# A change to a kernel

A Trainium2 kernel in raw Bass. Each change is traced through the code before it is run; then its result is given, and at the end why.

## The inputs

From the reference program:

~~~python
D_MODEL = 1024
BATCH = 1
SEQ = 1024
DEPTH = 2
N_MEM = 256
EPS = 1e-6
CHUNK = 64
CONV_W = 4
GLA_HEADS = 4
GLA_DK = 64
GLA_DV = 128
GLA_KEY = GLA_HEADS * GLA_DK
GLA_VAL = GLA_HEADS * GLA_DV
GLA_GATE_RANK = 16
GLA_GATE_NORM = 16.0
LRU_WIDTH = D_MODEL // 2
LRU_BLOCKS = 4
LRU_BLOCK = LRU_WIDTH // LRU_BLOCKS
LRU_C = 8.0
AB_IN = 2 * GLA_KEY + 2 * GLA_VAL + GLA_GATE_RANK + 2 * LRU_WIDTH
AB_MIX = GLA_VAL + LRU_WIDTH
GDN_HEADS = 8
GDN_DK = 128
GDN_DV = 128
GDN_KEY = GDN_HEADS * GDN_DK
GDN_VAL = GDN_HEADS * GDN_DV
GDN_CONV_CH = 2 * GDN_KEY + GDN_VAL
GDN_IN = GDN_CONV_CH + GDN_VAL + 2 * GDN_HEADS
XA_HEADS = 4
XA_DH = D_MODEL // XA_HEADS
D_FF = 4 * D_MODEL
N_EVEN = (DEPTH + 1) // 2
N_ODD = DEPTH // 2
kernel_name = "hybrid_gla_rglru_gdn_memxattn_block"
F32 = jnp.float32
~~~

The reference program's inputs, by name, type and shape:

~~~text
x: float32 [1, 1024, 1024]
mem: float32 [1, 256, 1024]
mix_pre_g: float32 [2, 1024]
mix_post_g: float32 [2, 1024]
ab_w_in: float32 [1, 1024, 2576]
gla_gk_w2: float32 [1, 16, 256]
gla_gk_b: float32 [1, 256]
gla_norm_g: float32 [1, 128]
lru_conv_w: float32 [1, 4, 512]
lru_conv_b: float32 [1, 512]
lru_w_a: float32 [1, 4, 128, 128]
lru_b_a: float32 [1, 512]
lru_w_x: float32 [1, 4, 128, 128]
lru_b_x: float32 [1, 512]
lru_lambda: float32 [1, 512]
ab_w_out: float32 [1, 1024, 1024]
gdn_w_in: float32 [1, 1024, 4112]
gdn_conv_w: float32 [1, 4, 3072]
gdn_a_log: float32 [1, 8]
gdn_dt_bias: float32 [1, 8]
gdn_norm_g: float32 [1, 128]
gdn_w_out: float32 [1, 1024, 1024]
xa_pre_g: float32 [2, 1024]
xa_mem_g: float32 [2, 1024]
xa_post_g: float32 [2, 1024]
xa_w_q: float32 [2, 1024, 1024]
xa_w_kv: float32 [2, 1024, 2048]
xa_w_o: float32 [2, 1024, 1024]
mlp_pre_g: float32 [2, 1024]
mlp_post_g: float32 [2, 1024]
mlp_w1: float32 [2, 1024, 4096]
mlp_w2: float32 [2, 4096, 1024]
~~~

## The kernel

This version passes the check below. Parts that the changes do not touch are left out, as marked.

~~~python
from contextlib import ExitStack
import concourse.bass as bass
from concourse import mybir
F32 = mybir.dt.float32
F32R = mybir.dt.float32r
U8 = mybir.dt.uint8
ALU = mybir.AluOpType
ACT = mybir.ActivationFunctionType
AX_X = mybir.AxisListType.X
ds = bass.ds
P = 128
D = 1024
SEQ = 1024
KT = D // P
HALF = 512
N_MEM = 256
CH = 128
NCH = SEQ // CH
LEVELS = 7
# ... lines 20 to 24 left out
GDN_H = 8
# ... lines 26 to 29 left out
           ("mlp_pre_g", 16), ("mlp_post_g", 16), ("lru_conv_w", 16), ("lru_conv_b", 4), ("lru_b_a", 4),
           ("lru_b_x", 4), ("lru_lambda", 4), ("gla_gk_b", 2), ("gla_norm_g", 1), ("gdn_conv_w", 96),
           ("gdn_norm_g", 1), ("gdn_dt_bias", 8), ("gdn_a_log", 8))
COL = {name: sum(k for _, k in VECTORS[:n]) for n, (name, _) in enumerate(VECTORS)}
N_COL = sum(k for _, k in VECTORS)
# ... lines 35 to 41 stand in the diff
    def at(self, name, i=0):
        return (i + self.AHEAD) * len(self.names) + (self.names.index(name) + 1)
# ... lines 44 to 52 stand in the diff
    def __call__(self, ins):
        ins.then_inc(self.sem, 1)
        self.k += 1
        self.eng.wait_ge(self.sem, self.base + self.k)
    def loop(self, n, per, body):
        base, self.k = self.base + self.k, 0
        with self.eng.Fori(0, n) as i:
            self.base = i * per + base if per else base
            body(i)
            assert self.k == per, (self.k, per)
        self.base, self.k = base + n * per, 0
class Plan:
    def __init__(self):
        self.banks, self.need = [], []
        self.slot, self.prev, self.nth, self.after, self.lag = [], [], [], [], []
        self.at, self.by_hand = {}, set()
        self.ring, self.last, self.held, self.count = 0, {}, {}, {}
# ... lines 70 to 81 left out
        self.last[bank] = len(self.banks)
        self.banks.append((bank,))
        return len(self.banks) - 1
    def block(self, slot, lag=1):
        n = len(self.slot)
        self.slot.append(slot)
        self.prev.append(self.held.get(slot))
        self.held[slot] = n
        self.count[slot] = self.count.get(slot, 0) + 1
        self.nth.append(self.count[slot])
# ... lines 92 to 97 left out
def schedule():
    plan = Plan()
    def here(name):
        plan.at[name] = (len(plan.slot), len(plan.banks))
# ... lines 102 to 143 left out
def build(nc, xT, memT, wstream, lru_w, gk_w2, pvec_in, consts_in, masks_in, outT):
    plan = schedule()
    NB = len(plan.slot)
    base = (nc.sbuf_base + 63) // 64 * 64
    with ExitStack() as ctx:
# ... lines 149 to 152 left out
        UNIT = SEQ * 4
# ... lines 154 to 158 left out
        whi = [place(f"whi{s}", at, [P, D], F32R) for s, at in enumerate(at_slot)]
        wraw = [place(f"wraw{s}", at + UNIT, [P, D], F32) for s, at in enumerate(at_slot)]
        wlo = [place(f"wlo{s}", at + UNIT, [P, D], F32R) for s, at in enumerate(at_slot)]
# ... lines 162 to 189 left out
        def out_of(u):
            return bank(plan.banks[u][0], len(plan.banks[u]))
        E = [slice(e * HALF, (e + 1) * HALF) for e in range(2)]
# ... lines 193 to 207 left out
        w_split = sem("w_split")
        unit_done = sem("unit_done")
# ... lines 210 to 255 left out
        ppe = [Steps(sem(f"gdn_prep_pe{g}"), "kt qt grow g vt z qk " + " ".join(f"q{n} t{n} x{n}" for n in inv))
               for g in range(2)]
        fpe = [Steps(sem(f"gdn_fin_pe{g}"), "ks vn su o") for g in range(2)]
        ope = [Steps(sem(f"gdn_out_pe{g}"), "ot") for g in range(2)]
        pact = [Steps(sem(f"gdn_prep_act{g}"), "kc eg E rk gt sq " + " ".join(f"q{n} t{n}" for n in inv) + " zd")
                for g in range(2)]
        fact = [Steps(sem(f"gdn_fin_act{g}"), "vn osq") for g in range(2)]
        oact = [Steps(sem(f"gdn_out_act{g}"), "ro hi") for g in range(2)]
        ppool = [Steps(sem(f"gdn_prep_pool{g}"), "LT qg kd") for g in range(2)]
        pdve = [Steps(sem(f"gdn_prep_dve{g}"), "m sc mn vb z at " + " ".join(f"z{n}" for n in inv)) for g in range(2)]
        fdve = [Steps(sem(f"gdn_fin_dve{g}"), "r st sv s ss") for g in range(2)]
        odve = [Steps(sem(f"gdn_out_dve{g}"), "o2 res lo") for g in range(2)]
# ... lines 268 to 332 left out
        def _(sp):
            def load(n, arrived=None):
                s = plan.slot[n]
                if plan.prev[n] is not None:
                    sp.wait_ge(unit_done, plan.after[plan.prev[n]] + 1)
# ... lines 338 to 341 left out
            for layer in range(2):
                n1 = plan.at[f"mlp{layer}.1"][0]
                for n in range(n, n1):
                    if n == plan.at["out0"][0] + 3:
                        sp.wait_ge(gqd.sem, gqd.at("q", NCH - 1))
                    if n == plan.at["out1"][0] + 3:
                        sp.wait_ge(fpe[1].sem, fpe[1].at("o", NCH - 1))
                    load(n)
                per_u = plan.at[f"mlp{layer}.2"][1] - plan.at[f"mlp{layer}.1"][1]
                with sp.Fori(0, MLP_G - 1) as g:
                    for k in range(2 * MLP_T):
                        s = plan.slot[n1 + k]
                        sp.wait_ge(unit_done, per_u * g + (plan.after[plan.prev[n1 + k]] + 1))
# ... lines 355 to 357 left out
            for e in range(2):
                for t in range(KT):
                    sp.wait_ge(h_new, 80 + 8 * e + t + 1)
                    sp.dma_start(outT[:, t, E[e]], hh(t, e)).then_inc(out_done, 16)
            sp.wait_ge(out_done, 16 * 2 * KT)
        @block.gpsimd
        def _(pool):
# ... lines 365 to 377 left out
            def split_lo(n):
                s = plan.slot[n]
                pool.wait_ge(w_hi, n + 1)
                nc.gpsimd.tensor_tensor(wlo[s][:], wraw[s][:], whi[s][:].bitcast(F32), ALU.subtract).then_inc(w_split, 1)
# ... lines 382 to 395 left out
            def gdn(p, g):
                pool.wait_ge(pact[g].sem, pact[g].at("E", p))
                ppool[g].done(nc.gpsimd.tensor_tensor(hd(5, g), hd(6, g), every(tri, 4), ALU.mult), "LT")
                pool.wait_ge(fpe[g].sem, fpe[g].at("o", p - 1))
                ppool[g].done(nc.gpsimd.tensor_tensor(un(18, g), un(4, g), un(0, g), ALU.mult), "qg")
                pool.wait_ge(pact[g].sem, pact[g].at("kc", p))
                ppool[g].done(nc.gpsimd.tensor_tensor(hd(17, g), hd(7, g), over(last_column(6, g), P), ALU.mult), "kd")
# ... lines 403 to 413 left out
            pool.wait_ge(w_split, ng + 2)
# ... lines 415 to 432 left out
        def _(eng):
# ... lines 434 to 438 left out
            def split_hi(n, arrived=0):
                assert n == count["split"], n
                count["split"] += 1
                s = plan.slot[n]
                eng.wait_ge(w_in[s], arrived + 16 * plan.nth[n])
                A(whi[s][:], wraw[s][:], ACT.Copy).then_inc(w_hi, 1)
# ... lines 445 to 469 left out
            def epilogue(u, t, e):
                splits(u)
                eng.wait_ge(unit_done, u + 1)
                square(out_of(u), e, t == 0)
                A(uh(t, e), out_of(u), ACT.Copy).then_inc(evac, 1)
# ... lines 475 to 525 left out
            def mixer_out(layer):
# ... lines 527 to 537 left out
                for k in range(2 * KT):
                    splits(u + k)
                    eng.wait_ge(unit_done, u + k + 1)
                    A(kv[:, k, :], out_of(u + k)[:, 0:N_MEM], ACT.Copy).then_inc(evac, 1)
# ... lines 542 to 552 left out
            def attention(layer):
# ... lines 554 to 567 left out
                def result(i):
                    h, e = HEADS[i]
                    eng.wait_ge(unit_done, u + (12 if e == 0 else 16))
                    eng.wait_ge(xa_o, k8 + i + 1)
                    A(act[:, 2 * h:2 * h + 2, 0, E[e]], work[:, 2 * h:2 * h + 2, E[e]], ACT.Copy).then_inc(hi_ready, 1)
# ... lines 573 to 609 left out
            def hidden(u, k, h0, g=0, per=0):
# ... lines 611 to 613 left out
                A(hid[:, t, 0, E[e]], hidf[:, t, 1, E[e]], ACT.Copy).then_inc(hid_hi, 1)
# ... lines 615 to 661 left out
            def mixer0():
                ua, ub = plan.at["mix0a"][1], plan.at["mix0b"][1]
                R, I = (lambda t: lin[:, t * SEQ:(t + 1) * SEQ]), (lambda t: lin[:, (4 + t) * SEQ:(5 + t) * SEQ])
                def evacuate(u, out, func, **kw):
                    eng.wait_ge(unit_done, u + 1)
                    A(out, out_of(u), func, **kw).then_inc(evac, 1)
# ... lines 668 to 720 left out
                    eng.wait_ge(gstate.sem, gstate.at("S", c - 1))
# ... lines 722 to 746 left out
                for c in range(NCH):
                    if c == NCH - 1:
                        eng.wait_ge(unit_done, ug + NCH)
# ... lines 750 to 767 left out
                    if c >= 5:
                        split_hi(plan.at["out0"][0] + c - 5)
# ... lines 770 to 777 left out
                split_hi(plan.at["out0"][0] + 3)
                eng.wait_ge(act_ready, 2 * KT)
            def mixer1():
# ... lines 781 to 788 left out
                def body(h, i=0):
# ... lines 790 to 797 left out
                        splits(u + 1, 16 * i)
                    silu(0, 0, 0)
                    if h:
                        splits(u + 2, 16 * i)
                    silu(1, 1, 0)
# ... lines 803 to 809 stand in the diff
                    A(unit(2), unit(8), ACT.Silu).then_inc(z_used, 1)
                    eng.wait_ge(z_used, i + (h + 2))
                    store(3, i + h, 0)
                for u in range(u0 - 4, u0 + 2):
                    splits(u)
# ... lines 815 to 818 left out
                A(beta, ba[:, :, 0:GDN_H], ACT.Sigmoid).then_inc(ba_sig, 1)
# ... lines 820 to 825 left out
                link.loop(GDN_H - 3, 0, lambda i: body(2, i))
                count["split"] += 4 * (GDN_H - 4)
                body(7)
                def in_dram(kind):
                    done = 16 + 32 * GDN_H
# ... lines 831 to 834 left out
                def loads(g, p):
                    eng.wait_ge(pdve[g].sem, pdve[g].at("at", p - 1))
                    eng.wait_ge(ppool[g].sem, ppool[g].at("qg", p - 1))
                    eng.wait_ge(fpe[g].sem, fpe[g].at("ks", p - 1))
                    for kind in (1, 0, 2):
                        load(kind, g, p)
                def key_squares(g, p):
                    eng.wait_ge(pdve[g].sem, pdve[g].at("sc", p - 1))
                    eng.wait_ge(ppe[g].sem, ppe[g].at("kt", p))
# ... lines 844 to 846 left out
                    eng.wait_ge(ppool[g].sem, ppool[g].at("kd", p - 1))
                    pact[g].done(A(un(7, g), gb(g, 1), ACT.Copy), "kc", p)
                def query_squares(g, p):
                    eng.wait_ge(fdve[g].sem, fdve[g].at("sv", p - 1))
# ... lines 851 to 854 left out
                    pact[g].done(last, "sq")
                def norms(g, p):
                    link(A(gs[g]["rk"], gs[g]["rk"], ACT.Ln, bias=eps_col))
                    pact[g].done(A(gs[g]["rk"], gs[g]["rk"], ACT.Exp, scale=-0.5), "rk")
                def state_decay(g, p):
                    eng.wait_ge(fdve[g].sem, fdve[g].at("sv", p - 1))
                    eng.wait_ge(ppool[g].sem, ppool[g].at("qg", p - 1))
                    eng.wait_ge(pdve[g].sem, pdve[g].at("m", p))
                    pact[g].done(A(un(4, g), gb(g, 0), ACT.Exp), "eg")
                def decay(g, p):
                    pact[g].done(A(un(6, g), un(6, g), ACT.Exp), "E")
                def token_decay(g, p):
                    pact[g].done(A(gs[g]["egt"], gs[g]["g"], ACT.Exp), "gt")
                def new_values(g, c):
                    eng.wait_ge(fpe[g].sem, fpe[g].at("vn", c))
                    fact[g].done(A(un(16, g), gb(g, 3), ACT.Copy), "vn")
                def output_squares(g, c):
                    eng.wait_ge(fpe[g].sem, fpe[g].at("o", c))
# ... lines 873 to 875 left out
                    fact[g].done(last, "osq")
                def output_rms(g, c):
                    eng.wait_ge(fdve[g].sem, fdve[g].at("ss", c))
                    link(A(gs[g]["ro"], gs[g]["oss"], ACT.Ln))
                    oact[g].done(A(gs[g]["ro"], gs[g]["ro"], ACT.Exp, scale=-0.5), "ro")
                def result_hi(g, c):
                    eng.wait_ge(odve[g].sem, odve[g].at("res", c))
                    met()
                    oact[g].done(A(act[:, 4 * g:4 * g + 4, 0, ds(c * CH, CH)], hd(19, g), ACT.Copy), "hi")
                def level(g, p, n):
                    eng.wait_ge(ppe[g].sem, ppe[g].at(f"q{n}", p))
                    if n == LEVELS - 2:
# ... lines 888 to 890 left out
                    pact[g].done(copy, f"q{n}")
                    eng.wait_ge(ppe[g].sem, ppe[g].at(f"t{n}", p))
                    pact[g].done(A(Xc[:, 2 * g:2 * g + 2, :], gb(g, 2)[:, 0:2 * P].rearrange("p (m n) -> p m n", m=2),
                                   ACT.Copy), f"t{n}")
                def diagonal(g, p):
                    for r, at in T64:
                        copy = A(heads(13)[r, 4 * g:4 * g + 4, at], Zc[r, 4 * g:4 * g + 4, :], ACT.Copy)
                    pact[g].done(copy, "zd")
                def slot(inverse, old, fin, prep):
                    if fin:
                        load(3, *fin)
# ... lines 902 to 909 left out
                    if fin:
                        new_values(*fin)
# ... lines 912 to 919 left out
                    if inverse and not (isinstance(inverse[1], int) and inverse[1] == NCH - 1):
# ... lines 921 to 925 left out
                        result_hi(*old)
                    if fin:
                        output_squares(*fin)
                    if inverse:
                        level(*inverse, 5)
# ... lines 931 to 953 stand in the diff
                eng.dma_start(hres[:, t, :], xT[:, t, :]).then_inc(x_tile_in[t], 16)
            eng.dma_start(unit(10), lru_w).then_inc(lruw_in, 16)
            eng.dma_start(small[0:16, 0:256], gk_w2).then_inc(lruw_in, 16)
            eng.dma_start(unit(14, 2), masks_in.rearrange("p m n -> p (m n)")).then_inc(mask_in, 16)
            eng.wait_ge(const_in, 32)
            eng.wait_ge(cols_set, 2)
            for n in range(3):
                split_hi(n)
# ... lines 962 to 974 left out
        def _(eng):
            V = nc.vector
            TT, TS, STT = V.tensor_tensor, V.tensor_scalar, V.scalar_tensor_tensor
            link = Chain(eng, dve_chain)
            count = {"sq": 0, "adds": 0, "normed": 0, "split": 0}
            def met():
                eng.sem_inc(dve_waits, 1)
            def split_lo(n, before=0):
                assert n == count["split"], n
                count["split"] += 1
                s = plan.slot[n]
                eng.wait_ge(w_hi, before + (n + 1))
                TT(wlo[s][:], wraw[s][:], whi[s][:].bitcast(F32), ALU.subtract).then_inc(w_split, 1)
            def splits(u, before=0):
                for n in plan.splits(u):
                    if n >= count["split"]:
                        split_lo(n, before)
# ... lines 992 to 1003 left out
            def chain(b, e, post, k0, pre, pre_k0, before):
# ... lines 1005 to 1010 left out
                def lo(t):
# ... lines 1012 to 1039 left out
            def convolve(x, out, w, bias, done):
# ... lines 1041 to 1044 left out
                for back in (1, 2, 3):
                    ins = STT(out=out[:, back:], in0=x[:, 0:SEQ - back], scalar=w(3 - back), in1=out[:, back:],
# ... lines 1047 to 1049 left out
                ins.then_inc(done, 1)
# ... lines 1051 to 1117 left out
            def attention(layer):
# ... lines 1119 to 1124 left out
                def query(k):
# ... lines 1126 to 1128 left out
                    eng.wait_ge(unit_done, u + k + 1)
# ... lines 1130 to 1141 left out
                def output(i):
                    h, e = HEADS[i]
                    eng.wait_ge(xa_v, k8 + i + 1)
                    V.tensor_copy(work[:, 2 * h:2 * h + 2, E[e]], ps[:, 6:8, :]).then_inc(xa_o, 1)
                done = [0]
                def result_lo(i):
                    h, e = HEADS[i]
                    done[0] += 1
                    eng.wait_ge(hi_ready, READY[f"xo{layer}"] + done[0])
                    TT(act[:, 2 * h:2 * h + 2, 1, E[e]], work[:, 2 * h:2 * h + 2, E[e]],
                       act[:, 2 * h:2 * h + 2, 0, E[e]].bitcast(F32), ALU.subtract).then_inc(act_ready, 1)
# ... lines 1153 to 1213 left out
            def mlp(layer):
                b = 3 * layer + 1
                h0 = 8 * MLP_G * layer
                def scaled(u, k, g=0, per=0):
                    t, e = k % 4, k // 4
                    eng.wait_ge(unit_done, per * g + (u + k + 1))
# ... lines 1220 to 1226 left out
                def total(u, k, g=0, per=0, first=False):
                    t, e = k % 8, k // 8
                    eng.wait_ge(unit_done, per * g + (u + 8 + k + 1))
                    if first:
                        V.tensor_copy(uh(t, e), out_of(u + 8 + k)).then_inc(evac, 1)
                    else:
                        TT(uh(t, e), uh(t, e), out_of(u + 8 + k), ALU.add).then_inc(evac, 1)
# ... lines 1234 to 1309 left out
            def mixer0():
# ... lines 1311 to 1317 left out
                def evacuate(u, out, factor=1.0):
                    eng.wait_ge(unit_done, u + 1)
# ... lines 1320 to 1407 left out
                def state(c):
                    eng.wait_ge(gfin.sem, gfin.at("s", c))
                    for h in range(GLA_H):
                        par, hp = h % 2, h // 2
                        rows = slice(64 * par, 64 * par + 64)
                        s = gla["S"][rows, h, :]
                        last = STT(out=s, in0=s, scalar=gla["decay"][c % 4][rows, hp, :],
                                   in1=bank(5)[rows, W2 + hp * P:W2 + (hp + 1) * P], op0=ALU.mult, op1=ALU.add)
                    gstate.done(last, "S")
                def gate(c):
                    t, e = c // 2, c % 2
                    eng.wait_ge(unit_done, ug + c + 1)
# ... lines 1420 to 1429 left out
                for c in range(NCH):
# ... lines 1431 to 1434 left out
                    if c:
                        state(c - 1)
# ... lines 1437 to 1441 left out
                count["split"] = plan.at["out0"][0] + 3
# ... lines 1443 to 1457 left out
                eng.wait_ge(w_split, plan.at["out0"][0] + 3)
                split_lo(plan.at["out0"][0] + 3)
            def mixer1():
                u, u0 = plan.at["mix1"][1], plan.at["mix1b"][1]
                def fresh(k):
                    splits(u + k)
                    eng.wait_ge(unit_done, u + k + 1)
                    TT(uh((0, 1, 10, 8)[k % 4], k // 4), out_of(u + k), uh(RSTD, k // 4), ALU.mult).then_inc(evac, 1)
# ... lines 1466 to 1477 left out
                def scaled(u, out, i=0):
                    splits(u, 4 * i)
                    eng.wait_ge(unit_done, 4 * i + (u + 1))
                    TT(out, out_of(u), unit(RSTD), ALU.mult).then_inc(evac, 1)
                def body(h, i=0):
# ... lines 1483 to 1488 stand in the diff
                            continue
                        src = unit(k % 2)
                        if h:
                            scaled(u + k, src, i)
                            eng.wait_ge(evac, 4 * i + (u + k + 1))
                        elif k == 2:
# ... lines 1495 to 1517 left out
                link.loop(GDN_H - 3, 9, lambda i: body(2, i))
                count["split"] += 4 * (GDN_H - 4)
                body(7)
                eng.wait_ge(silu_done, 3 * GDN_H + 3)
# ... lines 1522 to 1532 left out
                def scalars(g, p):
                    return V.tensor_copy(small[:, 200 + 48 * g:208 + 48 * g].rearrange("p (f h) -> p f h", f=2),
                                         small[:, 0:128].rearrange("p (f n) -> p f n", f=2)[:, :, ds(p * GDN_H + 4 * g, 4)])
                def differences(g, p):
                    on_pool(ppool[g], "kd", p - 1)
                    on_pe(ppe[g], "grow", p)
                    link(TT(hd(6, g), over(gs[g]["g"], CH), heads_of(gb(g, 0)), ALU.subtract))
                    pdve[g].done(STT(out=un(6, g), in0=un(6, g), scalar=-1.0, in1=un(6, g), op0=ALU.mult, op1=ALU.min), "m")
                def identity(g, p):
                    on_act(pact[g], "zd", p - 1)
                    link(V.tensor_copy(Zc[:, 4 * g:4 * g + 4, :], every(own, 4)))
                def factors(g, p):
                    on_act(pact[g], "gt", p)
# ... lines 1546 to 1568 left out
                def level(g, p, n):
# ... lines 1570 to 1585 left out
                    pdve[g].done(copy, f"z{n}")
                def rhs(g, c):
                    on_pe(fpe[g], "ks", c)
# ... lines 1589 to 1591 left out
                    fdve[g].done(last, "r")
                def next_scalars(g, c):
                    fdve[g].done(scalars(g, c if isinstance(c, int) and c == NCH - 1 else c + 1), "st")
                def kept_scalars(g, c):
                    TS(gs[g]["eq"], gs[g]["sq"], EPS * P, EPS * EPS * P, ALU.mult, ALU.add)
                    fdve[g].done(V.tensor_copy(gs[g]["egs"], last_column(4, g)), "sv")
                def state(g, c):
                    on_pe(fpe[g], "o", c)
                    for k in range(4):
                        s = hd(15, g)[:, k, :]
                        last = STT(out=s, in0=s, scalar=gs[g]["egs"][:, k:k + 1], in1=gb(g, 0)[:, k * P:(k + 1) * P],
                                   op0=ALU.mult, op1=ALU.add)
                    fdve[g].done(last, "s")
                def output_squares(g, c):
                    on_act(fact[g], "osq", c)
                    fdve[g].done(STT(out=gs[g]["oss"], in0=gs[g]["oss"], scalar=1.0 / P, in1=gs[g]["eq"], op0=ALU.mult,
                                     op1=ALU.add), "ss")
                def output_scaled(g, c):
                    on_act(oact[g], "ro", c)
                    odve[g].done(TT(hd(19, g), heads_of(gb(g, 3)), over(gs[g]["ro"], P), ALU.mult), "o2")
                def result(g, c):
                    on_pe(ope[g], "ot", c)
                    eng.wait_ge(loaded[g][3], 16 * c + 16)
                    odve[g].done(STT(out=un(19, g), in0=gb(g, 3), scalar=col("gdn_norm_g"), in1=un(3, g), op0=ALU.mult,
                                     op1=ALU.mult), "res")
                def result_lo(g, c):
                    on_act(oact[g], "hi", c)
                    odve[g].done(TT(act[:, 4 * g:4 * g + 4, 1, ds(c * CH, CH)], hd(19, g),
                                    act[:, 4 * g:4 * g + 4, 0, ds(c * CH, CH)].bitcast(F32), ALU.subtract), "lo")
                def slot(inverse, old, fin, prep):
# ... lines 1622 to 1637 left out
                    if inverse:
                        level(*inverse, 3)
                    if old:
                        result(*old)
                    if prep:
# ... lines 1643 to 1649 stand in the diff
                        kept_scalars(*inverse)
                    if prep:
                        seed(*prep)
                    if inverse:
                        level(*inverse, 5)
                    if fin:
# ... lines 1656 to 1678 stand in the diff
            for n in range(3):
                split_lo(n)
            first_lo()
            eng.wait_ge(mask_in, 16)
            link(V.tensor_copy(masks[:], unit(14, 2).rearrange("p (m n) -> p m n", n=P)))
# ... lines 1684 to 1692 left out
        def _(eng):
            mm, tr = nc.tensor.matmul, nc.tensor.transpose
# ... lines 1695 to 1697 left out
            def of_act(kt, hl, e):
                return act[:, kt, hl, E[e]]
            def of_hid(kt, hl, e):
                return hid[:, kt, hl, E[e]]
            def of_mem(kt, hl, e):
                return memhl[:, hl, kt * N_MEM:(kt + 1) * N_MEM]
            def units(pairs, e, rhs=of_act, kts=KT, first=0, width=HALF, ready=None, after=None, i=0, di=0):
                for kt in range(kts):
                    if ready:
                        eng.wait_ge(*ready(kt))
                    for n, u in pairs:
                        if kt == 0:
                            eng.wait_ge(w_split, 2 * MLP_T * i + (n + 1))
                            if plan.need[u] >= 0:
                                eng.wait_ge(evac, di * i + (plan.need[u] + 1))
                        s, at = plan.slot[n], first + kt * P
                        for hl, xp in ((0, 0), (0, 1), (1, 0)):
                            last = mm(out_of(u)[:, 0:width], (wlo if hl else whi)[s][:, at:at + P], rhs(kt, xp, e),
                                      start=kt == hl == xp == 0, stop=kt == kts - 1 and hl == 1)
                        if kt == kts - 1:
                            last.then_inc(unit_done, 1)
                    if after and kt in after:
                        after[kt]()
            def both_halves(n, u, i=0):
                eng.wait_ge(w_split, 4 * i + (n + 1))
                if plan.need[u] >= 0:
                    eng.wait_ge(evac, 4 * i + (plan.need[u] + 1))
                s = plan.slot[n]
                for kt in range(KT):
                    for hl, xp in ((0, 0), (0, 1), (1, 0)):
                        for e in range(2):
                            last = mm(out_of(u)[:, E[e]], (wlo if hl else whi)[s][:, kt * P:(kt + 1) * P],
                                      act[:, kt, xp, E[e]], start=kt == hl == xp == 0, stop=kt == KT - 1 and hl == 1)
                last.then_inc(unit_done, 1)
            def first_pair(n, u):
                eng.wait_ge(w_split, n + 2)
                for kt in range(KT):
                    eng.wait_ge(act_ready, kt + 1)
                    for j in range(2):
# ... lines 1737 to 1742 left out
                        if kt == KT - 1:
                            last.then_inc(unit_done, 1)
# ... lines 1745 to 1749 left out
            def stat(b, which):
                e = int(which in (POST_B, PRE_B))
                eng.wait_ge(sq_used, added(b, which))
                mm(bank(4 + e), ones, uh(SSQ, e), start=True, stop=True).then_inc(stat_done, 1)
            def mem_stat_(layer):
                eng.wait_ge(mem_ssq, layer + 1)
                mm(bank(7)[:, 0:N_MEM], ones, small[:, 0:N_MEM], start=True, stop=True).then_inc(mem_stat, 1)
# ... lines 1757 to 1783 left out
            def output_stat(c):
                eng.wait_ge(o_sq, c + 1)
                mm(bank(6), ones, sq[:], start=True, stop=True).then_inc(o_stat, 1)
# ... lines 1787 to 1905 left out
            def mixer0():
# ... lines 1907 to 1912 left out
                for t in range(LRU_T):
                    eng.wait_ge(lru_conv, t + 1)
                    for k in range(2):
# ... lines 1916 to 1921 left out
                        last.then_inc(unit_done, 1)
                for hp in range(2):
# ... lines 1924 to 1929 left out
                    last.then_inc(unit_done, 1)
# ... lines 1931 to 1954 left out
                    eng.wait_ge(gstate.sem, gstate.at("S", c - 1))
# ... lines 1956 to 1960 left out
                    eng.wait_ge(gstate.sem, gstate.at("S", c - 1))
# ... lines 1962 to 1978 left out
                def gate(c, kts):
                    n, u = ng + c // 2, ug + c
                    s = plan.slot[n]
                    if kts[0] == 0:
                        eng.wait_ge(w_split, n + 1)
# ... lines 1984 to 1989 left out
                    if kts[-1] == KT - 1:
                        last.then_inc(unit_done, 1)
                gate(0, range(KT))
                eng.wait_ge(evac, ub + 8)
                for c in range(NCH + 1):
                    more = c + 1 < NCH
# ... lines 1996 to 2010 left out
            def mixer1():
# ... lines 2012 to 2020 left out
                mm(bank(6)[:, 0:64], tri, unit(9)[:, 512:576], start=True, stop=True).then_inc(ba_cum, 1)
# ... lines 2022 to 2024 left out
                link.loop(GDN_H - 3, 0, head)
                def on(steps, name, i):
                    eng.wait_ge(steps.sem, steps.at(name, i))
                K, R, M, AT, Z, S, VN, KD, QG = (heads(t) for t in (1, 9, 10, 11, 13, 15, 16, 17, 18))
                def each(out, lhs, rhs, g, start=True, stop=True):
                    for h in H[g]:
                        last = mm(out[:, (h % 4) * P:(h % 4 + 1) * P], lhs[:, h, :], rhs[:, h, :], start=start, stop=stop)
# ... lines 2032 to 2036 left out
                def decays(g, p):
                    if isinstance(p, int) and p == 0:
                        eng.wait_ge(gdn_first, g + 1)
                    else:
                        on(fdve[g], "st", p - 1)
                    on(pdve[g], f"z{LEVELS - 2}", p - 1)
                    for k in range(4):
                        last = mm(gb(g, 0)[:, k * P:(k + 1) * P], gs[g]["g"][:, k:k + 1].to_broadcast([P, P]), ident,
                                  start=True, stop=True)
                    ppe[g].done(last, "grow")
                def raw_keys(g, p):
                    eng.wait_ge(loaded[g][1], 16 * p + 16)
                    ppe[g].done(turned(gb(g, 1), heads(1), g), "kt")
# ... lines 2050 to 2052 left out
                def raw_values(g, p):
                    eng.wait_ge(loaded[g][2], 16 * p + 16)
                    on(pact[g], "sq", p)
                    ppe[g].done(turned(gb(g, 2), heads(2), g), "vt")
                def gram(g, p):
                    on(pact[g], "kc", p)
                    ppe[g].done(each(gb(g, 1), K, K, g), "g")
                def scores(g, p):
                    on(pdve[g], "vb", p)
                    ppe[g].done(each(gb(g, 2), K, heads(0), g), "qk")
                def seed(g, p):
                    on(pdve[g], "mn", p)
                    met()
                    for h in H[g]:
                        for r, at in T64:
                            last = mm(gb(g, 1)[r, 64 * (h % 4):64 * (h % 4) + 64], M[r, h, at], ident[r, at], start=True,
                                      stop=True)
                    ppe[g].done(last, "z")
                def state_keys(g, c):
                    on(fdve[g], "s", c - 1)
                    on(odve[g], "o2", c - 1)
                    fpe[g].done(each(gb(g, 3), K, S, g), "ks")
                def new_values(g, c):
                    on(fdve[g], "r", c)
                    on(pact[g], "zd", c)
# ... lines 2078 to 2088 stand in the diff
                    for h in H[g][first:first + 2]:
                        o = gb(g, 3)[:, (h % 4) * P:(h % 4 + 1) * P]
                        mm(o, QG[:, h, :], S[:, h, :], start=True, stop=False)
                        last = mm(o, AT[:, h, :], VN[:, h, :], start=False, stop=True)
                    if first:
                        fpe[g].done(last, "o")
                def output_transposes(g, c):
                    on(odve[g], "o2", c)
                    if not (isinstance(c, int) and c == NCH - 1):
                        on(fdve[g], "r", c + 1)
                    ope[g].done(turned(gb(g, 3), heads(19), g), "ot")
                def products(g, n):
                    lv = LEVELS - 2 - n
                    for m in range(2):
                        for t, (r, at) in enumerate(T64):
                            for o, (ro, _) in enumerate(T64):
                                h = 4 * g + 2 * m + o
                                if lv:
                                    last = mm(gb(g, t)[ro, 32 * m:32 * m + 32], M[r, h, at],
                                              upper(Zc[r, h:h + 1, :], lv)[:, 0], start=True, stop=True)
                                elif t:
                                    last = mm(gb(g, 0)[ro, 64 * m:64 * m + 64], M[r, h, 0:64], Zc[r, h, :], start=True,
                                              stop=True)
                    return last
                def updates(g, n):
                    lv = LEVELS - 2 - n
                    for m in range(2):
                        for t, (r, at) in enumerate(T64):
                            for o, (ro, _) in enumerate(T64):
                                if lv:
                                    last = mm(gb(g, o)[r, 32 * m:32 * m + 32], Xc[ro, 2 * g + m, at], Qc[g][ro, t, m, :],
                                              start=True, stop=True)
                                elif not t:
                                    last = mm(gb(g, o)[r, 64 * m:64 * m + 64], Xc[ro, 2 * g + m, at], Qt[g][ro, m, :],
                                              start=True, stop=True)
                    return last
                def level(g, p, n, between):
                    on(pdve[g], f"z{n - 1}" if n else "z", p)
                    if n == 0:
                        on(fdve[g], "s", p - 1)
                    met()
                    ppe[g].done(products(g, n), f"q{n}")
                    if n == 0:
                        on(pdve[g], "at", p)
                    for m in range(2):
                        first = 4 * g + 2 * m
                        last = tr(gb(g, 2)[:, P * m:P * m + P], flat(Zc[:, first:first + 2, :]), ident)
                    ppe[g].done(last, f"t{n}")
                    between()
# ... lines 2138 to 2165 stand in the diff
                        else:
                            between()
                        if n == 0 and prep:
# ... lines 2169 to 2194 stand in the diff
                for k in range(4):
                    units([(n + k, u + 4 + k)], 1, after={3: lambda: mem_stat_(1)} if k == 0 else None)
            for s in (gpe, gfin, *ppe, *fpe, *ope):
                s.credit(eng)
            eng.wait_ge(const_in, 32)
# ... lines 2200 to 2206 left out
def host_arrays(x):
# ... lines 2208 to 2217 left out
    q, k, v, g, lr, lx, lg = np.split(w_in, [256, 512, 1024, 1536, 1552, 2064], axis=1)
# ... lines 2219 to 2221 left out
    for layer in range(2):
        if layer:
            w = x["gdn_w_in"][0]
            for h in range(GDN_H):
                if h == 1:
                    stream += blocks(w[:, 4 * GDN_H * P:])
                for kind in range(4):
                    at = kind * GDN_H * P + h * P
# ... lines 2230 to 2248 left out
    for level in range(LEVELS):
# ... lines 2250 to 2275 left out
~~~

## The check

Each version is built for the chip and then run in the instruction-level simulator with its race detector on. The run must end, and the outputs must be finite and agree with the reference within bounds. A version can fail by a data race, a semaphore race, a deadlock, NaN or inf, wrong values, a read of memory that it has not written, or a refusal by the build. The simulator fills memory that was never written with NaN and refuses most reads of bytes that still belong to an earlier tile.

## Change 1, to the kernel above

~~~diff
--- before.py
+++ after.py
@@ -35,7 +35,7 @@
 class Steps:
     AHEAD = 2
     def __init__(self, sem, names):
-        self.sem, self.names, self.next = sem, names.split(), 0
+        self.sem, self.names, self.next, self.left_out = sem, names.split(), 0, 0
     def credit(self, eng):
         self.eng = eng
         eng.sem_inc(self.sem, self.AHEAD * len(self.names))
@@ -44,9 +44,14 @@
     def done(self, ins, name, i=None):
         assert self.names[self.next] == name, (self.names[self.next], name)
         self.next = (self.next + 1) % len(self.names)
-        ins.then_inc(self.sem, 1)
+        ins.then_inc(self.sem, 1 + self.left_out)
+        self.left_out = 0
         if i is not None:
             self.eng.wait_ge(self.sem, self.at(name, i))
+    def leave_out(self, name):
+        assert self.names[self.next] == name, (self.names[self.next], name)
+        self.next = (self.next + 1) % len(self.names)
+        self.left_out += 1
 class Chain:
     def __init__(self, eng, sem):
         self.eng, self.sem, self.base, self.k = eng, sem, 0, 0
@@ -803,7 +808,10 @@
                     if h:
                         splits(u + 3, 16 * i)
                     silu(2, 1, 1)
-                    if h:
+                    if h == GDN_H - 1:
+                        for k in range(2):
+                            split_hi(plan.at["out1"][0] + k)
+                    elif h:
                         splits(u + 4, 16 * i)
                     eng.wait_ge(stored[0], 32 * i + (32 * h + 32))
                     eng.wait_ge(evac, 4 * i + (u + 4 if h else u0))
@@ -931,23 +939,21 @@
                         diagonal(*inverse)
                     if fin:
                         output_rms(*fin)
-                    if not prep:
-                        for k in range(3):
-                            split_hi(plan.at["out1"][0] + k)
                 nc.scalar.preload_act_table_set("natural_log_exp_and_others")
                 for kind in (1, 0, 2):
                     in_dram(kind)
                     for g in range(2):
                         load(kind, g, 0)
                 in_dram(3)
+                split_hi(plan.at["out1"][0] + 2)
                 gdn_slots(link, slot, 4)
                 load(3, 1, NCH - 1)
                 new_values(1, NCH - 1)
                 result_hi(0, NCH - 1)
                 output_squares(1, NCH - 1)
                 output_rms(1, NCH - 1)
+                split_hi(plan.at["out1"][0] + 3)
                 result_hi(1, NCH - 1)
-                split_hi(plan.at["out1"][0] + 3)
             for s in (gexp, gqd, gev, gout, *pact, *fact, *oact):
                 s.credit(eng)
             for t in range(KT):
@@ -1483,6 +1489,9 @@
                     u = u0 + 1 + 4 * (h - 1)
                     for k in range(4):
                         if k == 3:
+                            if h == GDN_H - 1:
+                                for j in range(2):
+                                    split_lo(plan.at["out1"][0] + j)
                             if h:
                                 eng.wait_ge(z_used, i + (h + 1))
                                 scaled(u + 3, unit(8), i)
@@ -1643,7 +1652,9 @@
                         values_(*prep)
                     if inverse:
                         level(*inverse, 4)
-                    if fin:
+                    if fin and not prep:
+                        fdve[fin[0]].leave_out("s")
+                    elif fin:
                         state(*fin)
                     if inverse:
                         next_scalars(*inverse)
@@ -1656,23 +1667,21 @@
                         output_squares(*fin)
                     if prep:
                         scores(*prep)
-                    else:
-                        for k in range(3):
-                            split_lo(plan.at["out1"][0] + k)
                     if old:
                         result_lo(*old)
                 for g in range(2):
                     scalars(g, 0).then_inc(gdn_first, 1)
+                split_lo(plan.at["out1"][0] + 2)
                 gdn_slots(link, slot, 8)
                 output_scaled(0, NCH - 1)
                 result(0, NCH - 1)
-                state(1, NCH - 1)
+                result_lo(0, NCH - 1)
+                fdve[1].leave_out("s")
                 output_squares(1, NCH - 1)
-                result_lo(0, NCH - 1)
                 output_scaled(1, NCH - 1)
+                split_lo(plan.at["out1"][0] + 3)
                 result(1, NCH - 1)
                 result_lo(1, NCH - 1)
-                split_lo(plan.at["out1"][0] + 3)
             for s in (gsel, gstate, *pdve, *fdve, *odve):
                 s.credit(eng)
             eng.wait_ge(const_in, 32)
@@ -2078,11 +2087,10 @@
                     on(pdve[g], f"z{LEVELS - 2}", c)
                     on(odve[g], "res", c - 1)
                     fpe[g].done(each(gb(g, 3), Z, R, g), "vn")
-                def state_update(g, c, more=True):
+                def state_update(g, c):
                     on(fact[g], "vn", c)
                     on(ppool[g], "kd", c)
-                    if more:
-                        on(pact[g], "eg", c + 1)
+                    on(pact[g], "eg", c + 1)
                     fpe[g].done(each(gb(g, 0), KD, VN, g), "su")
                 def output(g, c, first):
                     on(fdve[g], "s", c - 1)
@@ -2138,28 +2146,52 @@
                     on(pact[g], f"t{n}", p)
                     met()
                     ppe[g].done(updates(g, n), f"x{n}")
+                def of_out(k, kts):
+                    n, u = plan.at["out1"]
+                    s = plan.slot[n + k]
+                    if kts[0] == 0:
+                        eng.wait_ge(w_split, n + k + 1)
+                        for g in range(2):
+                            on(odve[g], "lo", NCH // 2 - 1)
+                        on(pdve[0], f"z{LEVELS - 2}", NCH - 1)
+                    for kt in kts:
+                        for hl, xp in ((0, 0), (0, 1), (1, 0)):
+                            last = mm(out_of(u + k), (wlo if hl else whi)[s][:, kt * P:(kt + 1) * P], act[:, kt, xp, E[0]],
+                                      start=kt == hl == xp == 0, stop=kt == KT - 1 and hl == 1)
+                    if kts[-1] == KT - 1:
+                        last.then_inc(unit_done, 1)
                 def slot(inverse, old, fin, prep):
                     def raw():
                         if prep:
                             raw_keys(*prep)
                             raw_queries(*prep)
+                        else:
+                            of_out(0, (0,))
                     def valued():
                         if fin:
                             new_values(*fin)
                     def squared():
                         if prep:
                             gram(*prep)
+                        else:
+                            of_out(0, (1, 2))
                     def turned_outputs():
                         if old:
                             output_transposes(*old)
                         if prep:
                             raw_values(*prep)
+                        else:
+                            of_out(0, (3,))
                     def rest():
                         if fin:
                             output(*fin, 2)
+                        if not prep:
+                            of_out(0, (4,))
                     def scored():
                         if prep:
                             scores(*prep)
+                        else:
+                            of_out(0, (5,))
                     for n, between in zip(inv, (raw, valued, squared, turned_outputs, rest, scored)):
                         if inverse:
                             level(*inverse, n, between)
@@ -2169,26 +2201,28 @@
                             decays(*prep)
                         if n == 1 and inverse:
                             state_keys(*inverse)
-                        if n == 2 and fin:
-                            state_update(*fin, more=prep)
+                        if n == 2 and fin and prep:
+                            state_update(*fin)
+                        if n == 2 and fin and not prep:
+                            fpe[fin[0]].leave_out("su")
                         if n == 3 and fin:
                             output(*fin, 0)
                         if n == 4 and prep:
                             seed(*prep)
                 gdn_slots(link, slot, 0)
                 n, u = plan.at["out1"]
+                of_out(0, (6, 7))
                 new_values(1, NCH - 1)
+                fpe[1].leave_out("su")
+                of_out(1, (0, 1, 2, 3))
                 output_transposes(0, NCH - 1)
-                for g in range(2):
-                    on(odve[g], "lo", NCH // 2 - 1)
-                on(odve[0], "res", NCH - 1)
-                units([(n, u)], 0)
-                state_update(1, NCH - 1, more=False)
                 output(1, NCH - 1, 0)
                 output(1, NCH - 1, 2)
-                units([(n + 1, u + 1)], 0)
-                units([(n + 2, u + 2)], 0)
+                of_out(1, (4, 5, 6, 7))
+                of_out(2, (0, 1, 2, 3))
                 output_transposes(1, NCH - 1)
+                of_out(2, (4, 5, 6, 7))
+                on(odve[0], "res", NCH - 1)
                 units([(n + 3, u + 3)], 0)
                 for g in range(2):
                     on(odve[g], "lo", NCH - 1)
~~~

### Trace

1. The diff, in order.
- `Steps` gains `left_out` and `leave_out(name)`; the next `done` increments by `1 + self.left_out`.
- ACT `body(7)`: two `split_hi` for out1 blocks 0 and 1, replacing `splits(u + 4, ...)`.
- ACT: the three splits at the end of the slot without prep are removed; block 2 is split before `gdn_slots`, block 3 before `result_hi(1, 7)`.
- DVE `body(7)`: two `split_lo` at k == 3.
- DVE slot: `state(*fin)` becomes `fdve.leave_out("s")` without prep; splits moved; the tail is reordered and `state(1, 7)` dropped.
- PE: `state_update` loses `more`. New `of_out` spreads out1 units 0 to 2 over the last slot and the tail. `state_update(0, 7)` and `state_update(1, 7)` become `leave_out("su")`.

2. Counts. `fpe` has the names "ks vn su o", so at("su", 7) = (7+2)*4+3 = 39 and at("o", 7) = 40. After vn the value is 38. The first `output` half signals nothing, and the second increments by 2, giving 40. `fdve` has "r st sv s ss": after sv the value is 9*5+3 = 48, s would be 49, and ss takes it to 50. Waits on "o", 7 (the `sp.wait_ge(fpe[1].sem, fpe[1].at("o", NCH - 1))` load and ACT's `output_squares`) still ask for 40, and "ss" asks for 50. The printed waits on "s" use c - 1 or p - 1, at most 6, so nobody needs the skipped value. The counts agree.

3. Name order. In the last slot inverse = (1,7), fin = (0,7) and old is (1,6), as the tail's `new_values(1, 7)` and `output_transposes(0, 7)` show. DVE's r, st and sv of (0,7) were issued in the slot where (0,7) was inverse, so `leave_out("s")` finds "s" next. In the tail, group 1 has also reached "s". On PE, vn comes at between 1, the leave-out after level 2 and `output` after level 3. The assertions hold.

4. Splits. ACT and DVE both assert `n == count["split"]`. The old code split out1 blocks 0, 1 and 2 next after `body(7)`, so the removed call did nothing at h == 7 and the new order is still 0, 1, 2, 3. DVE's split of block 3 waits `w_hi`, which ACT raises before `result_hi(1, 7)`. ACT needs only `output_rms(1, 7)` before that, and DVE gives its "ss" earlier. No cycle there. Only block out1+3 is held back on SP for `fpe[1]` "o", 7. That comes from `output(1, 7, 2)`, which does not depend on block 3, so this too is free of a cycle.

5. `of_out` reads act columns E[0], chunks 0 to 3. It waits `odve[g]` "lo", 3 for both groups, and `result_lo` waits for "hi" first. Both halves are written. Unit banks come from `schedule()`, which is left out; `of_out` has no `evac` wait but does wait `pdve[0]` "z5", 7. The bank check cannot be formed fully.

6. What did the removed `state_update` supply besides its product? Its waits were `on(fact[g], "vn", c)` and `on(ppool[g], "kd", c)`. `output` is `on(fdve[g], "s", c - 1)`, then matmuls reading `QG`, `S`, `AT` and `VN` and writing `gb(g, 3)`. The hunk holds exactly old lines 2078 to 2088, and the loop follows directly, so `output` has no other wait. `VN` is heads 16, written by ACT's `fact[g].done(A(un(16, g), gb(g, 3), ACT.Copy), "vn")`, which also reads `gb(g, 3)`. The question is what now orders ACT's copy before `output`.

7. Group 0, chunk 7. PE writes vn inside level(1, 7, 1). In the old slot PE waited fact "vn" after level 2 and before issuing q3. ACT therefore had to issue `new_values(*fin)` before its level 3 copies, or the passing kernel would have hung. `output(0, 7, 0)` comes after level 3, which waits `pact[1]` "t3". The Trainium skill's PSUM page says ScalarE's queue is strict FIFO, and the kernel itself signals only the last of several ops. The copy of (0,7) is thus covered by t3.

8. `QG` of (0,7): Pool writes qg before it reaches the later group's LT, and level(1, 7) most likely depends on LT(1,7) through DVE's "at". The lines of DVE `scores` are left out, so this cover is probable rather than shown.

9. Group 1, chunk 7, in the tail. PE issues `of_out(0, (6, 7))`, `new_values(1, 7)` (value 38), the leave-out, `of_out(1, (0, 1, 2, 3))`, `output_transposes(0, 7)`, `output(1, 7, 0)`. The waits between vn and output are:
- `of_out(1)`: `w_split`, raised by DVE in `body(7)`; "lo", 3; `pdve[0]` "z5", 7. All old.
- `output_transposes(0, 7)`: `odve[0]` "o2", 7. DVE's `output_scaled(0, 7)` waits `oact[0]` "ro", 7, which ACT gives in `output_rms(0, 7)` inside the last slot. ACT's tail order is `load(3, 1, 7)`, then `new_values(1, 7)`, so "ro" precedes the copy and says nothing about it. The `r` wait is skipped at c == 7.
- `output`: `fdve[1]` "s", 6. Old.

10. Could another engine carry the order back? ACT raises fact[1] "vn", 7 as (7+2)*2+1 = 19. Before PE's `output(1, 7, 0)` DVE runs only `output_scaled(0, 7)`; its `result(0, 7)` needs "ot" from PE and touches nothing of group 1. `Pool` has no printed wait on fact. No path from the copy to PE exists.

11. Consequence. With `fpe[1]` at 38, ACT may be reading `gb(1, 3)` into `un(16, 1)` while PE starts `mm(o, QG, S, start=True)` into the same bank, then reads `VN`. That is an unordered PE write against an ACT read of one PSUM bank, and an unordered SBUF write and read on unit 16. The twelve matmuls of `of_out(1, (0..3))` only make time pass. The same PSUM page asks for a semaphore guard per bank and quadrant.

12. QG of (1,7) has lost its wait too: only "kd", 7 ordered Pool's qg(1,7) ahead of this read in printed code. That is a second, similar hole.

13. Ranking: counts and order of names are sound, no cycle appears, and group 0 is covered by level 3. The hole in the tail at `output(1, 7, 0)` exists on every schedule, since the wait for `fact[1]` "vn", 7 went with `state_update(1, 7)`. The forecast is a data race on `gb(1, 3)` and `VN`.

Verdict before the run: it fails with a data race (chance of passing: 6 in 100).

### Result

The version failed with a data race.

~~~text
RaceCondition: Single-core race (core 0)
READ(work_69) without proper synchronization with prior op WRITE(work_69) which is Pool instruction #270, but this READ is only synchronized with Pool instructions through #269.
Prior Instruction I-877 :  PL TensorTensor wait:S[gdn_fin_pe1]>=R[Pool_tmp_866] out=[dt.float32@work_69_set+18944:[[20480, 128], [1, 512]]] in=[dt.float32@work_69_set+4608:[[20480, 128], [1, 512]], dt.float32@work_69_set+512:[[20480, 128], [1, 512]]] op=AluOpType.mult  update:S[gdn_prep_pool1]++1
Current Instruction I-14648 :  PE Matmult wait:S[gdn_fin_dve1]>=44 out=[dt.float32@ps_set+3584:[[4096, 128], [1, 128]]] in=[dt.float32@work_69_set+15872:[[20480, 128], [1, 128]], dt.float32@work_69_set+18944:[[20480, 128], [1, 128]]] start_tensor_calc=True stop_tensor_calc=False tile_size=(128, 128) tile_position=(0, 0) 
~~~

## Trying a fix

Step 12 found this fault: offset 18944 is group 1's half of unit 18, `QG`; the PE wait for 44, `fdve[1]` "s", 6, marks `output(1, NCH - 1, 0)`. Both removed operand waits must return; step 11 needs "vn". Group 0's dropped pair is mended too.

~~~diff
--- before.py
+++ after.py
@@ -2205,4 +2205,6 @@
                             state_update(*fin)
                         if n == 2 and fin and not prep:
+                            on(fact[fin[0]], "vn", fin[1])
+                            on(ppool[fin[0]], "kd", fin[1])
                             fpe[fin[0]].leave_out("su")
                         if n == 3 and fin:
@@ -2217,4 +2219,6 @@
                 of_out(1, (0, 1, 2, 3))
                 output_transposes(0, NCH - 1)
+                on(fact[1], "vn", NCH - 1)
+                on(ppool[1], "kd", NCH - 1)
                 output(1, NCH - 1, 0)
                 output(1, NCH - 1, 2)
~~~

"kd" follows "qg" in Pool's count, so its wait covers `QG`; "vn" orders ACT's copy before `VN` and `gb(1, 3)` are used. Both producers need only the earlier PE "vn" or preparation work, so no cycle appears. No count changes. The remaining risk is a second fault hidden by this one, such as a bank of `of_out` used without an `evac` wait, or an order that the dropped `state` supplied. Chance of passing: 83 in 100.

The patched version passed the check.

The run confirms that the patch cures the fault on `QG`; the patched version was not run on a chip. The two products stay dropped, and PE waits again at "vn" and "kd". "qg" in place of "kd" would order the reported read, but not what Pool's "kd" itself reads and writes, and group 1's "vn" is still needed for the pair of step 11. The account of the producers also left out a wait: Pool's "qg" of chunk 7 waits for `fpe[g]` "o", 6. PE issues that output in an earlier slot, so there is still no cycle. Group 0's pair was not tested alone; by step 7 its "vn" wait is redundant.

## Why change 1 failed

The deciding rule comes from the message and the code: a read needs a wait that covers its producer. Before the change, `state_update(1, NCH - 1, more=False)` ran first, and its "kd" wait, (7+2)·3+3 = 30, is one increment past "qg"; `leave_out("su")` kept the count only. The Trainium skill's architecture overview calls unsynchronised access between engines a real hazard, so a chip is exposed too. Whether the timing would strike is not run.

The trace in hindsight. The forecast was right. Step 6 decided it, by asking which waits left with `state_update`; step 12 names the reported pair. Step 13 ranked the `gb(1, 3)` and `VN` pair first, while the checker reported `QG`; both come from the same removed call. The ACT pair is not shown by any run, but the code leaves it open, and the patched version orders both. Steps 2, 9 and 10 hold in their counts. Step 8 rested on left-out lines. The message reports what PE is synchronised with at the later `output(1, NCH - 1, 0)`, not at group 0's output; the patch orders that read too. Step 5's bank check stays open in print, though the patched version passes with those banks unchanged.

To carry over. When a change drops a computation whose result is no longer needed but keeps its semaphore count, list every wait inside the dropped call and check whether later instructions on that engine read or overwrite what those waits covered.
